# A change to a kernel

A Trainium2 kernel in Tile for eight cores. Each change is traced through the code before it is run; then its result is given, and at the end why.

## The inputs

From the reference program:

~~~python
D_MODEL = 2048
BATCH = 1
SEQ = 512
DEPTH = 1
CHUNK = 64
Q_BLOCK = 128
HEAD_DIM = 64
N_HEADS_DIFF = D_MODEL // (4 * HEAD_DIM)
N_HEADS_SB = D_MODEL // (4 * HEAD_DIM)
N_HEADS_CH = D_MODEL // (4 * HEAD_DIM)
DIFF_WIDTH = N_HEADS_DIFF * 2 * HEAD_DIM
SB_WIDTH = N_HEADS_SB * HEAD_DIM
CH_WIDTH = N_HEADS_CH * HEAD_DIM
MIX_WIDTH = DIFF_WIDTH + SB_WIDTH + CH_WIDTH
QKV_WIDTH = 3 * MIX_WIDTH
LEFT_CHUNKS = 8
BAND = (LEFT_CHUNKS + 1) * CHUNK
MAX_REL = 128
N_REL = (CHUNK - 1) + MAX_REL + 1
D_FF = 5632
CONV_WIDTH = 3
NORM_EPS = 1e-6
SUBLN_EPS = 1e-5
kernel_name = 'hybrid_chunk_causal_diff_sb_band_encoder'
_drawn_inputs = setup_float32
def setup_float32(seed: int = 0) -> dict:
    key = jax.random.key(0)
    ks = jax.random.split(key, 20)
    def nrm(k, shape, scale):
        return jax.random.normal(k, shape, jnp.float32) * scale
    def gain(k, shape):
        return 1.0 + nrm(k, shape, 0.05)
    return {
        'x': nrm(ks[0], (BATCH, SEQ, D_MODEL), 1.0),
        'attn_norm': gain(ks[1], (DEPTH, D_MODEL)),
        'w_qkv': nrm(ks[2], (DEPTH, D_MODEL, QKV_WIDTH), D_MODEL ** -0.5),
        'lambda_q1': nrm(ks[3], (DEPTH, HEAD_DIM), 0.1),
        'lambda_k1': nrm(ks[4], (DEPTH, HEAD_DIM), 0.1),
        'lambda_q2': nrm(ks[5], (DEPTH, HEAD_DIM), 0.1),
        'lambda_k2': nrm(ks[6], (DEPTH, HEAD_DIM), 0.1),
        'diff_subln': gain(ks[7], (DEPTH, 2 * HEAD_DIM)),
        'sb_norm': gain(ks[8], (DEPTH, N_HEADS_SB, HEAD_DIM)),
        'rel_bias': nrm(ks[9], (DEPTH, N_HEADS_CH, N_REL), 0.2),
        'ch_norm': gain(ks[10], (DEPTH, N_HEADS_CH, HEAD_DIM)),
        'w_o': nrm(ks[11], (DEPTH, MIX_WIDTH, D_MODEL), MIX_WIDTH ** -0.5),
        'ffn_norm': gain(ks[12], (DEPTH, D_MODEL)),
        'w_gate': nrm(ks[13], (DEPTH, D_MODEL, D_FF), D_MODEL ** -0.5),
        'w_up': nrm(ks[14], (DEPTH, D_MODEL, D_FF), D_MODEL ** -0.5),
        'conv_w': nrm(ks[15], (DEPTH, CONV_WIDTH, D_FF), CONV_WIDTH ** -0.5),
        'conv_b': nrm(ks[16], (DEPTH, D_FF), 0.02),
        'w_down': nrm(ks[17], (DEPTH, D_FF, D_MODEL), D_FF ** -0.5),
        'final_norm': gain(ks[18], (D_MODEL,)),
    }
def setup_float32(seed=0):
    import zlib
    import numpy as np
    out = dict(_drawn_inputs(seed))
    spreads = {}
    factors = {'lambda_q1': 4.379,
     'lambda_k1': 3.175,
     'lambda_q2': 64.0,
     'sb_norm': 2.939,
     'ch_norm': 2.73,
     'conv_b': 6.856,
     'diff_subln': 4.242,
     'ffn_norm': 3.115}
    for name, (base, spread) in spreads.items():
        noise = np.random.default_rng([zlib.crc32(name.encode()), seed]).standard_normal(out[name].shape)
        drawn = base * np.exp(spread * noise) if base else spread * noise
        out[name] = jnp.asarray(drawn.astype(out[name].dtype))
    for name, factor in factors.items():
        out[name] = (out[name] * factor).astype(out[name].dtype)
    return out
def setup_inputs():
    return {k: jnp.asarray(v).astype(jnp.bfloat16) for k, v in setup_float32(0).items()}
~~~

## The kernel

This version passes the check below. Parts that the changes do not touch are left out, as marked.

~~~python
import numpy as np
import concourse.bass as bass
from concourse import mybir
BF = mybir.dt.bfloat16
F32 = mybir.dt.float32
ACT = mybir.ActivationFunctionType
ALU = mybir.AluOpType
AX = mybir.AxisListType
GROUPS = [list(range(8))]
CORES = ("core_a", "core_b", "hbm")
NEG = -30000.0
def input_shard_spec():
# ... lines 13 to 25 left out
def _alibi_table():
    p = np.arange(128)[:, None]
    j = np.arange(512)[None, :]
    dist = np.abs(p - j + 384).astype(np.float32)
    tab = np.stack([-(2.0 ** (-(h + 1))) * dist for h in range(8)]).astype(np.float32)
# ... lines 31 to 36 stand in the diff
    pid = SP.partition_id()
    pid_g = PL.partition_id()
    out = outs[0][0]
    x = ins["x"][0]
    alibi_dram = nc.inline_tensor(_alibi_table(), name="alibi_table")
    relrow_dram = nc.dram_tensor("relrow_scratch", [1, 640], BF)
    SC.preload_act_table_set("natural_log_exp_and_others")
    P = tc.sbuf_pool(name="persist", bufs=1)
# ... lines 45 to 54 stand in the diff
    wd6 = pp.tile([64, 8, 256], BF, name="wd6")
    ygd = [pp.tile([128, 8, 256], BF, name=f"ygd{h}") for h in range(2)]
    ygs = [pp.tile([128, 8, 256], BF, name=f"ygs{h}") for h in range(2)]
    xg = [[pp.tile([128, 8, 256 + 4 * m], BF, name=f"xg{h}_{m}") for m in range(2)] for h in range(2)]
    x1T = pp.tile([128, 2, 512], BF, name="x1T")
    xsend = [[pp.tile([128, 256 + 4 * m], BF, name=f"xsend{h}_{m}") for m in range(2)] for h in range(2)]
    ph1_cm = tc.sbuf_pool(name="ph1", bufs=1)
    p1 = ph1_cm.__enter__()
    w1 = p1.tile([128, 16, 2, 3, 64], BF, name="w1")
    w2 = p1.tile([128, 16, 3, 128], BF, name="w2")
    wd_flat = wd[:].rearrange("p r t d -> p (r t d)")
    x0 = p1.tile([128, 2, 2048], BF, name="x0")
    xs = [x0[:], wd_flat[:, 0:4096].rearrange("p (b d) -> p b d", b=2)]
    hT = [p1.tile([128, 16, 256], BF, name=f"hT{h}") for h in range(2)]
    xcol = p1.tile([128, 4, 256], BF, name="xcol")
# ... lines 70 to 73 left out
    ident = pp.tile([128, 128], BF, name="ident")
# ... lines 75 to 79 left out
    nones = pp.tile([128, 128], BF, name="nones")
    DVE.memset(nones[:], -1.0)
    negU = pp.tile([128, 128], BF, name="negU")
    PL.affine_select(out=negU[:], in_=nones[:], pattern=[[-1, 128]], compare_op=ALU.is_ge, fill=0.0, base=0, channel_multiplier=1)
    ones_b = pp.tile([128, 128], BF, name="ones_b")
    DVE.memset(ones_b[:], 1.0)
    ones_d = pp.tile([128, 128], BF, name="ones_d")
    DVE.memset(ones_d[:], 1.0 / 128)
    ones_s = pp.tile([128, 128], BF, name="ones_s")
# ... lines 89 to 91 left out
    onec = pp.tile([128, 1], BF, name="onec")
# ... lines 93 to 95 left out
    eps6 = pp.tile([128, 1], F32, name="eps6")
    DVE.memset(eps6[:], 1e-6)
    eps5 = pp.tile([128, 1], F32, name="eps5")
# ... lines 99 to 114 left out
    SC.dma_start(out=grow[:], in_=ins["attn_norm"][0].rearrange("(k p) -> k p", p=128))
    relb = pp.tile([2, 96], BF, name="relb")
    SC.dma_start(out=relb[:], in_=ins["rel_bias"][0, 0].rearrange("(a p) -> a p", p=96))
# ... lines 118 to 124 left out
    alibi = pp.tile([128, 512], BF, name="alibi")
# ... lines 126 to 132 left out
    for i, n in enumerate(("lambda_q1", "lambda_k1", "lambda_q2", "lambda_k2")):
# ... lines 134 to 136 left out
        cv = ins["conv_w"][0, j, :] if j < 3 else ins["conv_b"][0, :]
        PL.dma_start(out=prow[6 + 5 * j:11 + 5 * j, :], in_=cv[0:640].rearrange("(t p) -> t p", p=128))
    PL.dma_start(out=prow[26:29, 0:64], in_=ins["conv_w"][0, :, 640:704])
# ... lines 140 to 146 stand in the diff
    def cw(j, t, m):
        c = 6 + 5 * j + t if t < 5 else 26 + j
        return prm[0:m, c:c + 1]
    prm = pp.tile([128, 32], F32, name="prm")
    neglam = pp.tile([128, 1], F32, name="neglam")
# ... lines 152 to 158 stand in the diff
        lam2 = pp.tile([128, 2, 64], F32, name="lam2")
        l2 = DVE.tensor_tensor(lam2[:], lamv[:, 0:4:2, :], lamv[:, 1:4:2, :], ALU.mult)
        tc.add_manual_dep(l2.ins, after2.ins.name, mybir.DependencyInfo(mybir.DependencyClass.NoSync, mybir.DependencyReason.DATA), reason="order")
        lams = pp.tile([128, 2], F32, name="lams")
        DVE.tensor_reduce(lams[:], lam2[:], AX.X, ALU.add)
        lame = pp.tile([128, 2], F32, name="lame")
        SC.activation(lame[:], lams[:], ACT.Exp)
        DVE.tensor_tensor(neglam[:], lame[:, 1:2], lame[:, 0:1], ALU.subtract)
        DVE.tensor_scalar(neglam[:], neglam[:], -0.2, None, ALU.add)
        DVE.tensor_scalar(gy_f[:, 0:1], prm[:, 2:3], 0.8, None, ALU.mult)
        DVE.tensor_copy(gy_f[:, 1:2], prm[:, 3:4])
    qbc = p1.tile([128, 2, 512], BF, name="qbc")
    qa = p1.tile([128, 2, 512], BF, name="qa")
    for q in (qbc, qa):
        DVE.memset(q[64:128, 0, :], 0.0)
        DVE.memset(q[0:64, 1, :], 0.0)
    kbc = p1.tile([128, 512], BF, name="kbc")
    ka = p1.tile([128, 512], BF, name="ka")
    vbc = p1.tile([128, 4, 2, 64], BF, name="vbc")
    va = p1.tile([128, 4, 128], BF, name="va")
# ... lines 179 to 197 stand in the diff
            SC.activation(wd_flat[:, 4096 + b * 2048:6144 + b * 2048], xs[h][:, b, :], ACT.Square, accum_out=ssq[:, b:b + 1])
# ... lines 199 to 213 stand in the diff
                lq, lk = w2[:, k, 0, :], w2[:, k, 1, :]
            st, sp = k == 0, k == 15
# ... lines 216 to 223 stand in the diff
    def qkv_evac(h, g, qk, vv):
        q, kk, v = (qbc, kbc, vbc) if g == 1 else (qa, ka, va)
        cs = slice(h * 256, h * 256 + 256)
        lo, hi = slice(0, 64), slice(64, 128)
        DVE.scalar_tensor_tensor(q[lo, 0, cs], qk[lo, 0, :], 0.125, rb2[h][lo], ALU.mult, ALU.mult)
        if g == 1:
            DVE.tensor_tensor(kk[lo, cs], qk[hi, 0, :], rb2[h][hi], ALU.mult)
            DVE.scalar_tensor_tensor(q[hi, 1, cs], qk[lo, 1, :], 0.125, rb2[h][lo], ALU.mult, ALU.mult)
            d = DVE.tensor_tensor(kk[hi, cs], qk[hi, 1, :], rb2[h][hi], ALU.mult)
        else:
            DVE.scalar_tensor_tensor(q[hi, 1, cs], qk[hi, 0, :], 0.125, rb2[h][hi], ALU.mult, ALU.mult)
            d = DVE.tensor_tensor(kk[:, cs], qk[:, 1, :], rb2[h][:], ALU.mult)
        for b in range(2):
            o = v[:, 2 * h + b]
            if g == 1:
                o = o.rearrange("p s c -> p (s c)")
# ... lines 240 to 254 stand in the diff
        DVE.memset(relrow[:], 1.0)
        DVE.tensor_copy(relrow[:, 383:575], relp[:])
        DVE.tensor_scalar(relrow[:, 0:383], relrow[:, 0:383], relrow[:, 383:384], None, ALU.mult)
        DVE.tensor_scalar(relrow[:, 575:640], relrow[:, 575:640], relrow[:, 574:575], None, ALU.mult)
        SC.dma_start(out=relrow_dram[:, :], in_=relrow[:])
        band = pp.tile([128, 512], BF, name="band")
        src = relrow_dram[0:1, 0:512]
# ... lines 262 to 327 stand in the diff
        def scores():
            for m, q in enumerate(maps):
                s, j = tiles[m]
                PE.matmul(s[:, j, :], q[:, i * 128:(i + 1) * 128], kk[:, 0:W], start=j == 0, stop=False, skip_group_check=True)
                PE.matmul(s[:, j, :], flipm[:], table[:, 384 - i * 128:512], start=False, stop=True, skip_group_check=True)
                if not joint:
                    DVE.tensor_reduce(negm[:, m:m + 1], s[:, 0, :], AX.X, ALU.max, negate=True)
            if joint:
                DVE.tensor_reduce(negm[:, 0:nm], tiles[0][0][:], AX.X, ALU.max, negate=True)
            for m in range(nm):
                s, j = tiles[m]
                SC.activation(e[:, m, :W], s[:, j, :], ACT.Exp, bias=negm[:, m:m + 1], accum_out=ls[:, m:m + 1])
            rl = p1.tile([128, 2], F32, name=name + "r", tag=name + "r", bufs=2)
            DVE.reciprocal(rl[:, 0:nm], ls[:, 0:nm])
            if nm == 2:
                DVE.tensor_tensor(rl[:, 1:2], rl[:, 1:2], neglam[:], ALU.mult)
            for m in range(nm):
                DVE.tensor_scalar(dg[:, m, :], ident[:], rl[:, m:m + 1], None, ALU.mult)
        def normalise():
            first = True
            for kb in range(i + 1):
                for m in range(nm):
                    PE.matmul(pt[:, kb * 128:(kb + 1) * 128], e[:, m, kb * 128:(kb + 1) * 128], dg[:, m, :], start=first, stop=True, skip_group_check=True)
                    first = False
            if nm == 2:
                DVE.tensor_copy(pts[:, :W], pt)
# ... lines 354 to 400 stand in the diff
        def send(dst, src, sem):
            inc = cc.remote_dma_broadcast_einops(dst[:], src[:], remote_sem=sem, repeat="R p f -> S p R f")
            cc.wait_inc(sem, inc, acquire=[dst[:]])
        class OutProj:
# ... lines 405 to 449 stand in the diff
                tc.add_manual_dep(d.ins, paced[-n].ins.name, mybir.DependencyInfo(mybir.DependencyClass.Sync, mybir.DependencyReason.DATA), reason="pace")
            paced.append(d)
        SP.dma_start(out=xcol[:], in_=x[:, bass.ds(pid * 256, 256)].rearrange("(b p) d -> p b d", p=128))
        wo_d = ins["w_o"][0]
        SP.dma_start(out=wo[:, 0:8, :], in_=wo_d[0:1024, :].rearrange("(r p) d -> p r d", p=128))
        SP.dma_start(out=wo[0:64, 8:16, :], in_=wo_d[1024:1536, :].rearrange("(r p) d -> p r d", p=64))
        SP.dma_start(out=wo[64:128, 8:16, :], in_=wo_d[1536:2048, :].rearrange("(r p) d -> p r d", p=64))
        for c in range(8):
            rows, ks = slice(c * 256, (c + 1) * 256), slice(2 * c, 2 * c + 2)
# ... lines 459 to 533 stand in the diff
    actg = [[p2.tile([128 if t < 5 else 64, 8, 256], BF, name=f"ag{h}_{t}") for t in range(6)] for h in range(2)]
    og = [p2.tile([128, 8, 258], BF, name=f"og{i}") for i in range(4)]
    with tc.collective(replica_groups=GROUPS, shared_outs=[t[:] for a in actg for t in a] + [t[:] for t in og], sems=16) as cc:
        def send2(dst, src, sem):
            inc = cc.remote_dma_broadcast_einops(dst[:], src[:], remote_sem=sem, repeat="R p f -> S p R f")
            cc.wait_inc(sem, inc, acquire=[dst[:]])
        halo = [p2.tile([128, 2], BF, name=f"halo{t}") for t in range(6)]
        def ffn_act(h, t, gu):
            m = 128 if t < 5 else 64
            g = p2.tile([128, 2, 258], BF, name="gs", tag="gs", bufs=3)
# ... lines 544 to 549 left out
            else:
                DVE.tensor_tensor(g[0:64, 0, 2:258], gu[0:64, 0, :], rb2[h][0:64], ALU.mult)
                DVE.tensor_tensor(g[0:64, 1, 2:258], gu[64:128, 0, :], rb2[h][64:128], ALU.mult)
            if h == 0:
                DVE.tensor_copy(halo[t][0:m, :], g[0:m, 0, 256:258])
            c = p2.tile([128, 256], BF, name="cs", tag="cs", bufs=3)
            DVE.tensor_scalar(c[0:m], g[0:m, 0, 2:258], cw(2, t, m), None, ALU.mult)
            DVE.scalar_tensor_tensor(c[0:m], g[0:m, 0, 1:257], cw(1, t, m), c[0:m], ALU.mult, ALU.add)
            DVE.scalar_tensor_tensor(c[0:m], g[0:m, 0, 0:256], cw(0, t, m), c[0:m], ALU.mult, ALU.add)
            s = p2.tile([128, 256], BF, name="ss", tag="ss", bufs=3)
            SC.activation(s[0:m], c[0:m], ACT.Silu, bias=cw(3, t, m))
            a = p2.tile([128, 256], BF, name="as", tag="as", bufs=6)
            DVE.tensor_tensor(a[0:m], s[0:m], g[0:m, 1, 2:258], ALU.mult)
            send2(actg[h][t], a[0:m], cc.sems[h * 6 + t])
# ... lines 564 to 570 stand in the diff
                    PE.matmul(dn[:], actg[h][t][:, r, cs], wd[:, r, t, :], start=first, stop=False)
                    first = False
            for m in range(2):
                PE.matmul(dn[:, m * 128:(m + 1) * 128], x1T[:, m, i * 128:(i + 1) * 128], ident[:], start=False, stop=False, skip_group_check=True)
            for r in range(8):
                PE.matmul(dn[:], actg[h][5][:, r, cs], wd6[:, r, :], start=False, stop=r == 7)
            os_ = p2.tile([128, 258], BF, name="os", tag="os", bufs=2)
            jk = p2.tile([128, 256], BF, name="jk", tag="jk", bufs=2)
            sf = p2.tile([128, 1], F32, name="sf", tag="sf", bufs=2)
            SC.activation(jk[:], dn[:], ACT.Square, accum_out=sf[:])
            DVE.tensor_copy(os_[:, 256:257], sf[:])
            DVE.tensor_tensor(os_[:, 257:258], sf[:], os_[:, 256:257], ALU.subtract)
            DVE.tensor_tensor(os_[:, 0:256], dn[:], gfin[:], ALU.mult)
            send2(og[i], os_, cc.sems[12 + i])
        def final_tile(i):
            st = p2.tile([128, 1], F32, name="fst", tag="fst", bufs=2)
            DVE.tensor_reduce(st[:], og[i][:, :, 256:258], AX.XY, ALU.add)
            DVE.tensor_scalar(st[:], st[:], 1.0 / 2048, 1e-6, ALU.mult, ALU.add)
            PL.tensor_tensor(st[:], st[:], nhalf[:, 0:1], ALU.pow)
            o = p2.tile([128, 8, 256], BF, name="fo", tag="fo", bufs=2)
            DVE.tensor_scalar(o[:, 0:5, :], og[i][:, 0:5, 0:256], st[:], None, ALU.mult)
            SC.activation(o[:, 5:8, :], og[i][:, 5:8, 0:256], ACT.Copy, scale=st[:])
# ... lines 593 to 603 stand in the diff
                if i:
                    final_tile(i - 1)
# ... lines 606 to 609 left out
~~~

## The check

Each version is built for the chip and then run in the instruction-level simulator with its race detector on. The run must end, and the outputs must be finite and agree with the reference within bounds. A version can fail by a data race, a semaphore race, a deadlock, NaN or inf, wrong values, a read of memory that it has not written, or a refusal by the build. The simulator fills memory that was never written with NaN and refuses most reads of bytes that still belong to an earlier tile. Tile gives a tile its slot at its first write; tiles of one tag take their slots in the order in which the code first writes them, while other ready work may be reordered; a deadlock over slots is found when the kernel is built. The race detector takes semaphore waits and drains, with what follows from them, as order. Queue order serves between TensorE's matmuls and transposes, except in the row-tile case below; on another engine it does not order a compute instruction's write after an earlier compute instruction's read, whatever the distance. It also counts as data races, when nothing orders them, two engines on one PSUM bank and 32-partition quadrant, reads included; two matmuls from different row tiles of one tiling mode into one bank and quadrant; and two Pool instructions in which different Q7 cores both read or both write the same 16 partitions, the cores being counted from each operand's start partition. A wait on an engine's compute instruction covers its earlier compute instructions. Most reads of SBUF or PSUM bytes last written under another tensor's name are refused, padding included.

## Change 1, to the kernel above

~~~diff
--- before.py
+++ after.py
@@ -31,6 +31,45 @@
     mask = (j - 384) // 64 > p // 64
     tab = np.where(mask[None], np.float32(NEG), tab)
     return tab.reshape(8 * 128, 512)
+def interleave(chains, banks):
+    now, free, events = 0.0, banks, {}
+    live = [[g, 0.0, next(g)] for g in chains]
+    while live:
+        moved = True
+        while moved:
+            moved = False
+            for c in list(live):
+                while c[2] is not None and c[2][0] != "burst":
+                    kind, arg = c[2][0], c[2][1]
+                    if kind == "wait":
+                        if arg not in events:
+                            break
+                        c[1] = max(c[1], events[arg])
+                    elif kind == "take":
+                        if free < arg:
+                            break
+                        free -= arg
+                        c[1] = max(c[1], now)
+                    elif kind == "give":
+                        free += arg
+                    elif kind == "set":
+                        events[arg] = c[1] + c[2][2]
+                    elif kind == "lat":
+                        c[1] += arg
+                    c[2] = next(c[0], None)
+                    moved = True
+                if c[2] is None:
+                    live.remove(c)
+        ready = [c for c in live if c[2][0] == "burst"]
+        if not ready:
+            assert not live, [c[2] for c in live]
+            break
+        c = next((c for c in ready if c[1] <= now), None) or min(ready, key=lambda c: c[1])
+        now = max(now, c[1]) + c[2][1]
+        c[1] = now
+        c[2] = next(c[0], None)
+        if c[2] is None:
+            live.remove(c)
 def kernel(tc, ins, outs):
     nc = tc.nc
     PE, DVE, SC, PL, SP = nc.tensor, nc.vector, nc.scalar, nc.gpsimd, nc.sync
@@ -45,10 +84,8 @@
     pp = P.__enter__()
     psA_cm = tc.psum_pool(name="ps", bufs=1)
     ps = psA_cm.__enter__()
-    def bankA(shape, dt=F32, name="pa"):
-        return ps.tile(shape, dt, tag="A", bufs=3, name=name)
-    def bankG(shape, dt=F32, name="pg"):
-        return ps.tile(shape, dt, tag="G", bufs=4, name=name)
+    def bank(shape, dt=F32, name="pb"):
+        return ps.tile(shape, dt, tag="bank", bufs=8, name=name)
     wo = pp.tile([128, 16, 256], BF, name="wo")
     wgu = pp.tile([128, 16, 1408], BF, name="wgu")
     wd = pp.tile([128, 8, 5, 256], BF, name="wd")
@@ -140,7 +177,7 @@
     PL.dma_start(out=prow[29:30, 0:64], in_=ins["conv_b"][0:1, 640:704])
     gfin = pp.tile([128, 256], BF, name="gfin")
     PL.dma_start(out=gfin[:], in_=ins["final_norm"].rearrange("(o d) -> o d", o=1).broadcast_to([128, 256]))
-    gcol_p = bankG([128, 16], BF, name="gcol_p")
+    gcol_p = bank([128, 16], BF, name="gcol_p")
     PE.transpose(gcol_p[:], grow[:], ident[0:16, 0:16])
     gcol_f = pp.tile([128, 16], F32, name="gcol_f")
     DVE.tensor_copy(gcol_f[:], gcol_p[:])
@@ -152,7 +189,7 @@
     gy_f = pp.tile([128, 2], F32, name="gy_f")
     gffn_f = prm[:, 4:6]
     def parameters(after, after2):
-        prm_p = bankG([128, 32], BF, name="prm_p")
+        prm_p = bank([128, 32], BF, name="prm_p")
         tp_ = PE.transpose(prm_p[:, 0:31], prow[:], ident[0:31, 0:31])
         tc.add_manual_dep(tp_.ins, after.ins.name, mybir.DependencyInfo(mybir.DependencyClass.NoSync, mybir.DependencyReason.DATA), reason="order")
         DVE.tensor_copy(prm[:, 0:31], prm_p[:, 0:31])
@@ -179,19 +216,21 @@
     rb2 = [pp.tile([128, 256], F32, name=f"rb{h}") for h in range(2)]
     rst = [p1.tile([128, 2], F32, name=f"rst{h}") for h in range(2)]
     def broadcast_rows(pool, r, dst):
-        rh = pool.tile([128, 2], BF, name="rh", tag="rh", bufs=1)
+        rh = pool.tile([128, 2], BF, name="rh", tag="rh", bufs=2)
         DVE.tensor_copy(rh[:], r[:])
-        parts = pool.tile([128, 2, 2], F32, name="rpt", tag="rpt", bufs=1)
+        parts = pool.tile([128, 2, 2], F32, name="rpt", tag="rpt", bufs=2)
         DVE.tensor_copy(parts[:, 0, :], rh[:])
         DVE.tensor_tensor(parts[:, 1, :], r[:], rh[:], ALU.subtract)
         dg = pool.tile([128, 2, 2, 128], BF, name="dgr", tag="dgr", bufs=1)
         for l in range(2):
             for b in range(2):
                 DVE.tensor_scalar(dg[:, l, b, :], ident[:], parts[:, l, b:b + 1], None, ALU.mult)
-        rp = bankG([128, 256], name="rp")
-        for l in range(2):
-            PE.matmul(rp[:], ones_b[:], dg[:, l].rearrange("p b c -> p (b c)"), start=l == 0, stop=l == 1)
-        DVE.tensor_copy(dst[:], rp[:])
+        def finish():
+            rp = bank([128, 256], name="rp")
+            for l in range(2):
+                PE.matmul(rp[:], ones_b[:], dg[:, l].rearrange("p b c -> p (b c)"), start=l == 0, stop=l == 1)
+            DVE.tensor_copy(dst[:], rp[:])
+        return finish
     def rms_x(h):
         ssq = p1.tile([128, 2], F32, name=f"ssq{h}")
         for b in range(2):
@@ -199,15 +238,14 @@
         lg = p1.tile([128, 2], F32, name=f"lg{h}")
         SC.activation(lg[:], ssq[:], ACT.Ln, scale=1.0 / 2048, bias=eps6[:])
         SC.activation(rst[h][:], lg[:], ACT.Exp, scale=-0.5)
-        broadcast_rows(p1, rst[h], rb2[h])
     def transpose_chunk(h, c):
-        tp = bankG([128, 4, 256], BF, name="tp")
+        tp = bank([128, 4, 256], BF, name="tp")
         for j in range(4):
             for b in range(2):
                 PE.transpose(tp[:, j, b * 128:(b + 1) * 128], xs[h][:, b, (4 * c + j) * 128:(4 * c + j + 1) * 128], ident[:])
         DVE.tensor_tensor(hT[h][:, 4 * c:4 * c + 4, :], tp[:], gcol_f[:, 4 * c:4 * c + 4].unsqueeze(2).broadcast_to([128, 4, 256]), ALU.mult)
-    def qk_chunk(h, g, c, qk):
-        for k in range(4 * c, 4 * c + 4):
+    def qk_steps(h, g, ks, qk):
+        for k in ks:
             if g == 1:
                 lq, lk = (w1[:, k, t, 0:2].rearrange("p s c -> p (s c)") for t in range(2))
             else:
@@ -216,8 +254,8 @@
             PE.matmul(qk[:, 0, :], lq, hT[h][:, k, :], start=st, stop=sp, skip_group_check=True)
             last = PE.matmul(qk[:, 1, :], lk, hT[h][:, k, :], start=False, stop=sp, skip_group_check=True)
         return last
-    def v_chunk(h, g, c, vv):
-        for k in range(4 * c, 4 * c + 4):
+    def v_steps(h, g, ks, vv):
+        for k in ks:
             rv = w1[:, k, :, 2, :] if g == 1 else w2[:, k, 2, :]
             for b in range(2):
                 PE.matmul(vv[:, 2 * h + b, :], hT[h][:, k, b * 128:(b + 1) * 128], rv, start=k == 0 and b == 0 and h == 0, stop=k == 15, skip_group_check=True)
@@ -240,15 +278,15 @@
             SC.activation(o, vv[:, 2 * h + b, :], ACT.Copy, scale=rst[h][:, b:b + 1])
         return d
     def qkv_tiles():
-        return bankA([128, 2, 256], name="qk")
+        return bank([128, 2, 256], name="qk")
     def v_tile():
-        return bankA([128, 4, 128], name="vv")
+        return bank([128, 4, 128], name="vv")
     def band_table():
         relc = pp.tile([96, 2], BF, name="relc")
-        relc_p = bankG([96, 2], BF, name="relc_p")
+        relc_p = bank([96, 2], BF, name="relc_p")
         PE.transpose(relc_p[:], relb[:], ident[0:2, 0:2])
         DVE.tensor_copy(relc[:], relc_p[:])
-        relp = bankG([1, 192], name="relp")
+        relp = bank([1, 192], name="relp")
         PE.matmul(relp[:, 0:96], relc[:, 1:2], anti96[:], start=True, stop=True)
         PE.matmul(relp[:, 96:192], relc[:, 0:1], anti96[:], start=False, stop=True, skip_group_check=True)
         relrow = pp.tile([1, 640], BF, name="relrow")
@@ -262,66 +300,70 @@
         SC.dma_start(out=band[:], in_=bass.AP(src.tensor, src.offset, [[1, 128], [1, 512]]))
         PL.memset(band[64:128, 448:512], NEG)
         return band
+    def pv(oT, rows, cols, lhs, rhs, first):
+        PE.matmul(oT[rows, 0, cols], lhs, rhs, start=first, stop=True, skip_group_check=True)
     def stick_breaking(h, oT):
         blocks = [(0, 256), (1, 128)] if h == 0 else [(0, 256), (1, 256), (2, 256), (3, 128)]
         tiles = [blocks[i:i + 2] for i in range(0, len(blocks), 2)]
         where = {}
-        zs, sps = [], []
-        for ti, bl in enumerate(tiles):
-            W = sum(w for _, w in bl)
-            z = bankG([128, W], name="z")
-            off = 0
-            for i, (kb, w) in enumerate(bl):
-                PE.matmul(z[:, off:off + w], kbc[:, kb * 128:(kb + 1) * 128], qbc[:, 0, h * 256 + 256 - w:h * 256 + 256], start=i == 0, stop=True, skip_group_check=True)
-                where[kb] = (ti, off, w)
-                off += w
-            zs.append(z)
-        for ti, bl in enumerate(tiles):
-            W = sum(w for _, w in bl)
-            e = p1.tile([128, 512], F32, name="sbe", tag="sbe", bufs=2)
-            DVE.tensor_scalar(e[:, :W], zs[ti][:], 40.0, None, ALU.min)
-            SC.activation(e[:, :W], e[:, :W], ACT.Exp)
-            SC.activation(e[:, :W], e[:, :W], ACT.Ln, bias=1.0)
-            sp = p1.tile([128, 512], BF, name="sbsp", tag="sbsp", bufs=2)
-            DVE.tensor_tensor(sp[:, :W], zs[ti][:], e[:, :W], ALU.max)
-            sps.append(sp)
+        zs, sps, aas = [], [], []
         def diag_off(kb):
             return where[kb][1] + (128 if kb == 2 * h + 1 and where[kb][2] == 256 else 0)
         def mask(t, kb):
             d = t[:, diag_off(kb):diag_off(kb) + 128]
             PL.affine_select(out=d, in_=d, pattern=[[1, 128]], compare_op=ALU.is_gt, fill=0.0, base=0, channel_multiplier=-1)
-        for kb in (2 * h, 2 * h + 1):
-            mask(sps[where[kb][0]], kb)
-        for kb, w in blocks:
-            ti, off, _ = where[kb]
-            PE.matmul(zs[ti][:, off:off + w], negU[:], sps[ti][:, off:off + w], start=False, stop=True, skip_group_check=True)
-            for kb2, w2_ in blocks[kb + 1:]:
-                t2, o2, _ = where[kb2]
-                PE.matmul(zs[ti][:, off + w - w2_:off + w], nones[:], sps[t2][:, o2:o2 + w2_], start=False, stop=True, skip_group_check=True)
-        aas = []
-        for ti, bl in enumerate(tiles):
-            W = sum(w for _, w in bl)
-            a = p1.tile([128, 512], BF, name="sba", tag="sba", bufs=2)
-            SC.activation(a[:, :W], zs[ti][:], ACT.Exp)
-            aas.append(a)
-        for kb in (2 * h, 2 * h + 1):
-            mask(aas[where[kb][0]], kb)
-        for n, (kb, w) in enumerate(blocks):
-            ti, off, _ = where[kb]
-            PE.matmul(oT[0:64, 256 - w:256], vbc[:, kb, 0, :], aas[ti][:, off:off + w], start=n == 0, stop=n == len(blocks) - 1, skip_group_check=True)
-    def softmax_block(i, maps, table, flipm, kk, name, bank=bankG):
+        def scores():
+            for ti, bl in enumerate(tiles):
+                W = sum(w for _, w in bl)
+                z = bank([128, W], name="z")
+                off = 0
+                for i, (kb, w) in enumerate(bl):
+                    PE.matmul(z[:, off:off + w], kbc[:, kb * 128:(kb + 1) * 128], qbc[:, 0, h * 256 + 256 - w:h * 256 + 256], start=i == 0, stop=True, skip_group_check=True)
+                    where[kb] = (ti, off, w)
+                    off += w
+                zs.append(z)
+            for ti, bl in enumerate(tiles):
+                W = sum(w for _, w in bl)
+                e = p1.tile([128, 512], F32, name="sbe", tag="sbe", bufs=2)
+                DVE.tensor_scalar(e[:, :W], zs[ti][:], 40.0, None, ALU.min)
+                SC.activation(e[:, :W], e[:, :W], ACT.Exp)
+                SC.activation(e[:, :W], e[:, :W], ACT.Ln, bias=1.0)
+                sp = p1.tile([128, 512], BF, name="sbsp", tag="sbsp", bufs=2)
+                DVE.tensor_tensor(sp[:, :W], zs[ti][:], e[:, :W], ALU.max)
+                sps.append(sp)
+            for kb in (2 * h, 2 * h + 1):
+                mask(sps[where[kb][0]], kb)
+        def suffix():
+            for kb, w in blocks:
+                ti, off, _ = where[kb]
+                PE.matmul(zs[ti][:, off:off + w], negU[:], sps[ti][:, off:off + w], start=False, stop=True, skip_group_check=True)
+                for kb2, w2_ in blocks[kb + 1:]:
+                    t2, o2, _ = where[kb2]
+                    PE.matmul(zs[ti][:, off + w - w2_:off + w], nones[:], sps[t2][:, o2:o2 + w2_], start=False, stop=True, skip_group_check=True)
+            for ti, bl in enumerate(tiles):
+                W = sum(w for _, w in bl)
+                a = p1.tile([128, 512], BF, name="sba", tag="sba", bufs=2)
+                SC.activation(a[:, :W], zs[ti][:], ACT.Exp)
+                aas.append(a)
+            for kb in (2 * h, 2 * h + 1):
+                mask(aas[where[kb][0]], kb)
+        def values():
+            for n, (kb, w) in enumerate(blocks):
+                ti, off, _ = where[kb]
+                pv(oT, slice(0, 64), slice(256 - w, 256), vbc[:, kb, 0, :], aas[ti][:, off:off + w], n == 0)
+        return scores, suffix, values
+    def softmax_block(i, maps, table, flipm, kk, name):
         W = (i + 1) * 128
         nm = len(maps)
         negm = p1.tile([128, 2], F32, name=name + "m", tag=name + "m", bufs=2)
         ls = p1.tile([128, 2], F32, name=name + "l", tag=name + "l", bufs=2)
         e = p1.tile([128, nm, 512], BF, name=name + "e", tag=name + "e", bufs=2)
         joint = nm * W <= 512
-        banks = bank if isinstance(bank, (list, tuple)) else [bank] * nm
         if joint:
-            s = banks[0]([128, nm, W], name="s")
+            s = bank([128, nm, W], name="s")
             tiles = [(s, m) for m in range(nm)]
         else:
-            tiles = [(banks[m]([128, 1, W], name="s"), 0) for m in range(nm)]
+            tiles = [(bank([128, 1, W], name="s"), 0) for m in range(nm)]
         pt = tiles[0][0][:].rearrange("p m w -> p (m w)")[:, 0:W]
         dg = p1.tile([128, 2, 128], BF, name=name + "d", tag=name + "d", bufs=2)
         pts = p1.tile([128, 512], BF, name=name + "p", tag=name + "p", bufs=2)
@@ -354,47 +396,52 @@
             else:
                 SC.activation(pts[:, :W], pt, ACT.Copy)
         return scores, normalise, pts
-    def band_attention(h, oT):
-        for i in (2 * h, 2 * h + 1):
+    def attention_block(i, oT, started, diff):
+        if diff:
+            scores, normalise, pts = softmax_block(i, [qa[:, 0, :], qa[:, 1, :]], alibi, ident, ka, "a")
+        else:
             scores, normalise, pts = softmax_block(i, [qbc[:, 1, :]], band, anti, kbc, "c")
-            scores()
-            normalise()
-            o = (i % 2) * 128
+        def values():
+            cols = slice((i % 2) * 128, (i % 2) * 128 + 128)
             for kb in range(i + 1):
-                PE.matmul(oT[64:128, o:o + 128], vbc[:, kb, 1, :], pts[:, kb * 128:(kb + 1) * 128], start=kb == 0 and i % 2 == 0, stop=kb == i, skip_group_check=True)
-    def diff_block(i, oT, bank):
-        scores, normalise, pts = softmax_block(i, [qa[:, 0, :], qa[:, 1, :]], alibi, ident, ka, "a", bank)
-        def values():
-            o = (i % 2) * 128
-            for kb in range(i + 1):
-                PE.matmul(oT[:, o:o + 128], va[:, kb, :], pts[:, kb * 128:(kb + 1) * 128], start=kb == 0 and i % 2 == 0, stop=kb == i, skip_group_check=True)
+                w = pts[:, kb * 128:(kb + 1) * 128]
+                if diff:
+                    pv(oT, slice(0, 128), cols, va[:, kb, :], w, not started)
+                else:
+                    pv(oT, slice(64, 128), cols, vbc[:, kb, 1, :], w, not started)
+                started.append(1)
         return scores, normalise, values
     def head_norm(oT, ones, eps, g, ysend):
         sq = p1.tile([128, 256], BF, name="sq", tag="sq", bufs=2)
-        SC.activation(sq[:], oT[:], ACT.Square)
-        ss = bankG([128, 256], name="ss")
-        PE.matmul(ss[:], ones[:], sq[:], start=True, stop=True)
-        r = p1.tile([128, 256], F32, name="rr", tag="rr", bufs=1)
-        SC.activation(r[:], ss[:], ACT.Ln, bias=eps[:])
-        SC.activation(r[:], r[:], ACT.Exp, scale=-0.5)
-        DVE.scalar_tensor_tensor(ysend[:], oT[:], g, r[:], ALU.mult, ALU.mult)
+        SC.activation(sq[:], oT[:, 0, :], ACT.Square)
+        def finish():
+            ss = oT[:, 1, :]
+            PE.matmul(ss, ones[:], sq[:], start=False, stop=True, skip_group_check=True)
+            r = p1.tile([128, 256], F32, name="rr", tag="rr", bufs=1)
+            SC.activation(r[:], ss, ACT.Ln, bias=eps[:])
+            SC.activation(r[:], r[:], ACT.Exp, scale=-0.5)
+            DVE.scalar_tensor_tensor(ysend[:], oT[:, 0, :], g, r[:], ALU.mult, ALU.mult)
+        return finish
     korder = list(range(0, 16, 2)) + list(range(1, 16, 2))
-    def ffn_matmul(h, t):
-        gu = bankA([128, 2, 256], name="gu")
-        for n, k in enumerate(korder):
+    def ffn_steps(h, t, gu, ns):
+        for n in ns:
+            k = korder[n]
             xk = xg[h][k % 2][:, k // 2, 0:256]
             if t < 5:
                 for i in range(2):
                     PE.matmul(gu[:, i, :], wgu[:, k, i * 768 + t * 128:i * 768 + (t + 1) * 128], xk, start=n == 0 and i == 0, stop=n == 15, skip_group_check=True)
             else:
                 PE.matmul(gu[:, 0, :], wgu[:, k, 640:768], xk, start=n == 0, stop=n == 15)
+    def ffn_matmul(h, t):
+        gu = bank([128, 2, 256], name="gu")
+        ffn_steps(h, t, gu, range(16))
         return gu
     def rms_x1(h, pool):
         st = pool.tile([128, 2], F32, name="st", tag="st", bufs=2)
         DVE.tensor_reduce(st[:], xg[h][1][:, :, 256:260].rearrange("p r (l b) -> p b r l", b=2), AX.XY, ALU.add)
         DVE.tensor_scalar(st[:], st[:], 1.0 / 2048, 1e-6, ALU.mult, ALU.add)
         PL.tensor_tensor(st[:], st[:], nhalf[:], ALU.pow)
-        broadcast_rows(pool, st, rb2[h])
+        return broadcast_rows(pool, st, rb2[h])
     ys_d = [p1.tile([128, 256], BF, name=f"ysd{h}") for h in range(2)]
     ys_s = [p1.tile([128, 256], BF, name=f"yss{h}") for h in range(2)]
     with tc.collective(replica_groups=GROUPS, shared_outs=[t[:] for t in ygd + ygs + xg[0] + xg[1]], sems=8) as cc:
@@ -405,45 +452,50 @@
             def __init__(self, h):
                 self.h = h
                 self.sq = p1.tile([128, 2, 256], BF, name="sqx", tag="sqx", bufs=1)
-                self.xo = [bankG([128, 256], name="xo") for _ in range(2)]
+                self.xo = [bank([128, 2, 256], name="xo") for _ in range(2)]
             def residual(self, m):
                 for b in range(2):
-                    PE.matmul(self.xo[m][:, b * 128:(b + 1) * 128], xcol[:, 2 * self.h + b, m * 128:(m + 1) * 128], ident[:], start=b == 0, stop=False, skip_group_check=True)
-            def heads(self, m, diff):
+                    PE.matmul(self.xo[m][:, 0, b * 128:(b + 1) * 128], xcol[:, 2 * self.h + b, m * 128:(m + 1) * 128], ident[:], start=b == 0, stop=False, skip_group_check=True)
+            def heads(self, m, diff, rs):
                 src, base = (ygd, 0) if diff else (ygs, 8)
-                for r in range(8):
-                    PE.matmul(self.xo[m][:], wo[:, base + r, m * 128:(m + 1) * 128], src[self.h][:, r, :], start=False, stop=diff and r == 7, skip_group_check=True)
+                for r in rs:
+                    PE.matmul(self.xo[m][:, 0, :], wo[:, base + r, m * 128:(m + 1) * 128], src[self.h][:, r, :], start=False, stop=diff and r == 7, skip_group_check=True)
             def done(self, m):
-                h, xo = self.h, self.xo[m]
-                DVE.tensor_scalar(xsend[h][m][:, 0:256], xo[:], gffn_f[:, m:m + 1], None, ALU.mult)
+                h, xo = self.h, self.xo[m][:, 0, :]
+                DVE.tensor_scalar(xsend[h][m][:, 0:256], xo, gffn_f[:, m:m + 1], None, ALU.mult)
                 if m == 0:
                     send(xg[h][0], xsend[h][0], cc.sems[4 + 2 * h])
-                SC.activation(self.sq[:, m, :], xo[:], ACT.Square)
-                SC.activation(x1T[:, m, h * 256:h * 256 + 256], xo[:], ACT.Copy)
+                SC.activation(self.sq[:, m, :], xo, ACT.Square)
+                SC.activation(x1T[:, m, h * 256:h * 256 + 256], xo, ACT.Copy)
             def sumsq(self):
                 h = self.h
-                s1 = bankG([128, 2], name="s1")
+                s1 = self.xo[0][:, 1, 0:2]
                 for m in range(2):
                     for b in range(2):
-                        PE.matmul(s1[:, b:b + 1], self.sq[:, m, b * 128:(b + 1) * 128], onec[:], start=b == 0 and m == 0, stop=m == 1, skip_group_check=True)
-                DVE.tensor_copy(xsend[h][1][:, 256:258], s1[:])
-                DVE.tensor_tensor(xsend[h][1][:, 258:260], s1[:], xsend[h][1][:, 256:258], ALU.subtract)
+                        PE.matmul(s1[:, b:b + 1], self.sq[:, m, b * 128:(b + 1) * 128], onec[:], start=False, stop=m == 1, skip_group_check=True)
+                DVE.tensor_copy(xsend[h][1][:, 256:258], s1)
+                DVE.tensor_tensor(xsend[h][1][:, 258:260], s1, xsend[h][1][:, 256:258], ALU.subtract)
                 send(xg[h][1], xsend[h][1], cc.sems[5 + 2 * h])
         qk1, qk3, vv1 = qkv_tiles(), qkv_tiles(), v_tile()
-        transpose_chunk(0, 0)
-        transpose_chunk(1, 0)
-        band = band_table()
-        for c in range(1, 4):
-            transpose_chunk(0, c)
-            transpose_chunk(1, c)
-        rms_x(0)
-        rms_x(1)
-        for c in range(4):
-            qk_chunk(0, 1, c, qk1)
-            last = qk_chunk(1, 1, c, qk3)
-            v_chunk(0, 1, c, vv1)
-            v_chunk(1, 1, c, vv1)
-        qkv_evac(0, 1, qk1, vv1)
+        with tc.manual_schedule(engines={mybir.EngineType.PE, mybir.EngineType.DVE}):
+            transpose_chunk(0, 0)
+            transpose_chunk(1, 0)
+            band = band_table()
+            for c in range(1, 4):
+                transpose_chunk(0, c)
+                transpose_chunk(1, c)
+            rms_x(0)
+            rms_x(1)
+            for c in range(4):
+                ks = range(4 * c, 4 * c + 4)
+                qk_steps(0, 1, ks, qk1)
+                last = qk_steps(1, 1, ks, qk3)
+                v_steps(0, 1, ks, vv1)
+                v_steps(1, 1, ks, vv1)
+            for f in [broadcast_rows(p1, rst[h], rb2[h]) for h in range(2)]:
+                f()
+            qkv_evac(0, 1, qk1, vv1)
+            parameters(last, qkv_evac(1, 1, qk3, vv1))
         paced = []
         def pace(d, n=3):
             if len(paced) >= n:
@@ -459,75 +511,134 @@
             pace(SP.dma_start(out=wgu[:, ks, 0:704], in_=ins["w_gate"][0, rows, :].rearrange("(k p) f -> p k f", p=128)))
             pace(SP.dma_start(out=wgu[:, ks, 768:1408], in_=ins["w_up"][0, rows, 0:640].rearrange("(k p) f -> p k f", p=128)))
             pace(SP.dma_start(out=wgu[:, ks, 704:768], in_=ins["w_up"][0, rows, 640:704].rearrange("(k p) f -> p k f", p=128)))
-        oTd = [None, None]
-        oTs = [None, None]
-        def attention_sc(h):
-            oTs[h] = bankG([128, 256], name="oTs")
-            stick_breaking(h, oTs[h])
-            band_attention(h, oTs[h])
-            head_norm(oTs[h], ones_s, eps6, gy_f[:, 1:2], ys_s[h])
-            send(ygs[h], ys_s[h], cc.sems[2 * h])
-        def attention_d(h):
-            oTd[h] = ps.tile([128, 256], F32, tag="T", bufs=1, name="oTd")
-            for i in (2 * h, 2 * h + 1):
-                for step in diff_block(i, oTd[h], bankA):
-                    step()
-            head_norm(oTd[h], ones_d, eps5, gy_f[:, 0:1], ys_d[h])
-            send(ygd[h], ys_d[h], cc.sems[2 * h + 1])
-        parameters(last, qkv_evac(1, 1, qk3, vv1))
-        attention_sc(0)
         wdd = ins["w_down"][0].rearrange("(r f) d -> r f d", r=8)
         for r in range(8):
             pace(SP.dma_start(out=wd[:, r], in_=wdd[r, 0:640, :].rearrange("(t p) d -> p t d", p=128)))
         pace(SP.dma_start(out=wd6[:], in_=wdd[:, 640:704, :].rearrange("r p d -> p r d")))
-        attention_sc(1)
-        qk2, vv2 = qkv_tiles(), v_tile()
-        for c in range(4):
-            qk_chunk(0, 2, c, qk2)
-        for c in range(4):
-            v_chunk(0, 2, c, vv2)
-        qkv_evac(0, 2, qk2, vv2)
-        attention_d(0)
-        qk4 = qkv_tiles()
-        for c in range(4):
-            qk_chunk(1, 2, c, qk4)
-            v_chunk(1, 2, c, vv2)
-        qkv_evac(1, 2, qk4, vv2)
+        oTs, oTd, gus = {}, {}, {}
+        starts = {("s", 0): [], ("s", 1): [], ("d", 0): [], ("d", 1): []}
+        def sb_chain(h):
+            nz = h + 1
+            yield "take", nz + 1
+            oTs[h] = bank([128, 2, 256], name="oTs")
+            scores, suffix, values = stick_breaking(h, oTs[h])
+            yield "set", f"oTs{h}", 0.0
+            yield "burst", 0.2 * nz
+            scores()
+            yield "lat", 3.2 + 0.8 * nz
+            yield "burst", 0.4 * nz
+            suffix()
+            yield "lat", 1.2 + 0.6 * nz
+            yield "burst", 0.3 * nz
+            values()
+            yield "give", nz
+            yield "set", f"sb{h}", 0.0
+        def softmax_chain(i, diff):
+            h = i // 2
+            nb = 2 if diff and i >= 2 else 1
+            yield "wait", f"qa{h}" if diff else f"oTs{h}"
+            if diff and i % 2:
+                yield "wait", f"oTd{h}"
+            yield "take", nb + (diff and i % 2 == 0)
+            if diff and i % 2 == 0:
+                oTd[h] = bank([128, 2, 256], name="oTd")
+                yield "set", f"oTd{h}", 0.0
+            oT = oTd[h] if diff else oTs[h]
+            scores, normalise, values = attention_block(i, oT, starts["d" if diff else "s", h], diff)
+            yield "burst", (0.14 * (i + 1)) * (1 + diff)
+            scores()
+            yield "lat", 1.9 + 0.2 * i + diff * (0.6 + 0.3 * i)
+            yield "burst", 0.066 * (i + 1) * (1 + diff)
+            normalise()
+            yield "lat", 0.7 + 0.1 * i
+            yield "burst", 0.066 * (i + 1)
+            values()
+            yield "give", nb
+            yield "set", f"{'d' if diff else 'c'}{i}", 0.0
+        def norm_chain(h, diff):
+            for e in ([f"d{2 * h}", f"d{2 * h + 1}"] if diff else [f"sb{h}", f"c{2 * h}", f"c{2 * h + 1}"]):
+                yield "wait", e
+            if diff:
+                f = head_norm(oTd[h], ones_d, eps5, gy_f[:, 0:1], ys_d[h])
+            else:
+                f = head_norm(oTs[h], ones_s, eps6, gy_f[:, 1:2], ys_s[h])
+            yield "lat", 0.9
+            yield "burst", 0.14
+            f()
+            if diff:
+                send(ygd[h], ys_d[h], cc.sems[2 * h + 1])
+            else:
+                send(ygs[h], ys_s[h], cc.sems[2 * h])
+            yield "set", f"yg{'d' if diff else 's'}{h}", 5.2
+            yield "lat", 1.8
+            yield "give", 1
+        vshared = {}
+        def qkv_chain(h):
+            if h == 0:
+                yield "take", 2
+                vshared[0] = v_tile()
+            else:
+                yield "wait", "qkv0"
+                yield "take", 1
+            qk, vv = qkv_tiles(), vshared[0]
+            for k in range(16):
+                yield "burst", 0.4
+                qk_steps(h, 2, [k], qk)
+                v_steps(h, 2, [k], vv)
+            qkv_evac(h, 2, qk, vv)
+            yield "set", f"qkv{h}", 0.0
+            yield "set", f"qa{h}", 1.6
+            yield "lat", 1.6
+            yield "give", 1 + h
+        def out_chain(h):
+            if h:
+                yield "wait", "x1T0"
+            yield "wait", f"ygs{h}"
+            yield "take", 2
+            o = OutProj(h)
+            for m in range(2):
+                yield "burst", 0.14
+                o.residual(m)
+                for j in range(2):
+                    yield "burst", 0.53
+                    o.heads(m, False, range(4 * j, 4 * j + 4))
+            yield "wait", f"ygd{h}"
+            for m in range(2):
+                for j in range(2):
+                    yield "burst", 0.53
+                    o.heads(m, True, range(4 * j, 4 * j + 4))
+                o.done(m)
+                yield "set", f"x{h}_{m}", 4.2 + 1.2 * m
+            yield "set", f"x1T{h}", 0.0
+            yield "lat", 1.2
+            yield "burst", 0.06
+            o.sumsq()
+            yield "lat", 0.5
+            yield "give", 2
+        def ffn_chain(t):
+            yield "wait", "x0_0"
+            yield "take", 1
+            gus[t] = bank([128, 2, 256], name="gu")
+            for n in range(16):
+                if n == 8:
+                    yield "wait", "x0_1"
+                yield "burst", 0.27
+                ffn_steps(0, t, gus[t], [n])
+        def rms_chain():
+            yield "wait", "x0_1"
+            yield "take", 1
+            f = rms_x1(0, p1)
+            yield "lat", 2.8
+            yield "burst", 0.27
+            f()
+            yield "give", 1
+        chains = [norm_chain(0, False), norm_chain(0, True), norm_chain(1, False), norm_chain(1, True), rms_chain(),
+                  sb_chain(0), softmax_chain(0, False), softmax_chain(1, False), sb_chain(1),
+                  softmax_chain(0, True), softmax_chain(1, True), softmax_chain(2, True), softmax_chain(3, True),
+                  softmax_chain(2, False), softmax_chain(3, False),
+                  qkv_chain(0), qkv_chain(1), out_chain(0), out_chain(1), ffn_chain(0), ffn_chain(1)]
         with tc.manual_schedule(engines={mybir.EngineType.PE}):
-            oTd[1] = ps.tile([128, 256], F32, tag="T", bufs=1, name="oTd")
-            o0 = OutProj(0)
-            for m in range(2):
-                o0.residual(m)
-            o0.heads(0, False)
-            sc2, nm2, vl2 = diff_block(2, oTd[1], [bankA, bankA])
-            sc3, nm3, vl3 = diff_block(3, oTd[1], [bankA, bankG])
-            sc2()
-            sc3()
-            o0.heads(1, False)
-            nm2()
-            o0.heads(0, True)
-            o0.done(0)
-            vl2()
-            nm3()
-            o0.heads(1, True)
-            o0.done(1)
-            vl3()
-            o0.sumsq()
-            o1 = OutProj(1)
-            for m in range(2):
-                o1.residual(m)
-            o1.heads(0, False)
-            head_norm(oTd[1], ones_d, eps5, gy_f[:, 0:1], ys_d[1])
-            send(ygd[1], ys_d[1], cc.sems[3])
-            o1.heads(1, False)
-            gus = [ffn_matmul(0, 0)]
-            rms_x1(0, p1)
-            o1.heads(0, True)
-            o1.done(0)
-            o1.heads(1, True)
-            o1.done(1)
-            gus.append(ffn_matmul(0, 1))
-            o1.sumsq()
+            interleave(chains, 8)
     ph1_cm.__exit__(None, None, None)
     ph2_cm = tc.sbuf_pool(name="ph2", bufs=1, reuse_waits="tile")
     p2 = ph2_cm.__enter__()
@@ -564,7 +675,7 @@
         def down_tile(i):
             h, b = i // 2, i % 2
             cs = slice(b * 128, b * 128 + 128)
-            dn = bankA([128, 256], name="dn")
+            dn = bank([128, 256], name="dn")
             first = True
             for t in range(5):
                 for r in range(8):
@@ -593,11 +704,14 @@
             SP.dma_start(out=out[i * 128:(i + 1) * 128, :], in_=o[:].rearrange("p r d -> p (r d)"))
         with tc.manual_schedule():
             tiles = [(h, t) for h in range(2) for t in range(6)]
+            gus = [gus[0], gus[1]]
             for n, ht in enumerate(tiles):
+                if n == 2:
+                    finish_rms = rms_x1(1, p2)
+                if n == 3:
+                    finish_rms()
                 if n + 2 < len(tiles):
                     gus.append(ffn_matmul(*tiles[n + 2]))
-                if n == 2:
-                    rms_x1(1, p2)
                 ffn_act(*ht, gus[n])
             for i in range(4):
                 down_tile(i)
~~~

### Trace

1. Hunks in order.
 - `interleave` is new. It is a build-time list scheduler over generators with a bank count and events.
 - `bankA`, `bankG` and tag `T` (3+4+1 slots) become one tag `bank`, `bufs=8`.
 - `gcol_p`, `prm_p`, `tp`, `qk`, `vv`, `relc_p`, `relp`, `rp` and `dn` move to that tag.
 - `broadcast_rows` returns `finish`; `rh` and `rpt` go to 2 slots and `dgr` stays at 1.
 - qk, v and ffn work is split into single k steps.
 - `stick_breaking` and the softmax blocks are split into stages; oT becomes `[128, 2, 256]`, with `ss` in its second half.
 - `s1` moves into `xo[0][:, 1, 0:2]`, with `start=False`.
 - The first phase runs under `manual_schedule` for PE and DVE, attention under one for PE only; the wd loads are traced earlier.
 - In phase 2, `rms_x1` runs at n=2 and `finish_rms` at n=3.

2. PSUM space. Eight slots of one bank are 8 × 2 KiB = 16 KiB, all of PSUM. `[128, 2, 256]` F32 is 2048 B, exactly one bank. No printed tile exceeds it.

3. `dgr` with one slot. The list comprehension runs `broadcast_rows` for h=0 and h=1 before either `f()`. Does DVE wait for ever at the second dg? The DVE order is dg0, rh1, parts1, dg1, rp copy 0, rp copy 1. dg1 needs dg0 released, and dg0's last reader is f0's matmul on PE. That matmul needs only dg0 and a bank. Banks held then are qk1, qk3 and vv1; each tp is freed by an earlier DVE multiply. PE reaches it without dg1, so the cycle does not form. `rh` and `rpt` each have two slots.

4. `parameters(last, qkv_evac(1, 1, qk3, vv1))` inside the manual block. `last` precedes `tp_` on PE, and the returned `d` precedes `l2` on DVE, so both manual edges agree with the order.

5. Written bits for `ss`. The Trainium skill's PSUM page says a `first_mm` matmul clears the bits of the whole 2 KiB bank on the quadrants it writes, and a later matmul overwrites where the bit is clear. For oTs, rows 0:64 get a start at n=0 and rows 64:128 get one from the first traced band block. For oTd, the first traced block starts on all rows. Columns 256:512 are then clear in all four quadrants, so `PE.matmul(ss, ..., start=False` overwrites. `started.append(1)` leaves one start per group; the second block's columns are clear as well. No start comes after a partial sum on the same rows.

6. Written bits for `s1`. `residual` starts at b==0 on xo[0], clearing columns 256:258. In `sumsq`, m=0 overwrites each column and m=1 adds. The result is correct. SC reads `xo` and PE writes `s1` in one bank of one tensor, which Tile orders.

7. Does an event precede its instruction? `out_chain` yields `set x0_1` after `done(1)`, but `xg[0][1]` is sent in `sumsq()`, one burst later. `rms_chain` waits for `x0_1`, takes one bank, and on the next advance runs `rms_x1(0, p1)` at once, since only bursts obey time. With a free bank it would trace a read of `xg[0][1]` before its writer. The bank count must therefore be run.

8. Run of `interleave`, first part. Takes: sb0 2, c0 1, c1 1, sb1 3, c2 1: free 0. Bursts end: sb0 0.20, c0 0.34, c1 0.62, sb1 1.02, c2 1.44. c0 values end at 3.07, its bank goes to c3. c1 values end at 3.78 and c2's at 5.08: free 2, qkv0 takes both. sb0 values end at 6.98 (free 1). Norm s0 ends at 8.18 (free 2) and sets ygs0 to 13.38; out0 takes both.

9. Middle part. c3 gives at 8.84, sb1 gives 2 at 9.84, norm s1 gives 1 at 11.18: free 4. qkv0 ends at 13.98: free 5. qkv1 takes 1, d0 2, d1 1: free 1. d0 gives at 19.42 and d1 at 20.61: free 3. qkv1 ends at 21.82 and gives 2: free 5. d2 takes 3, d3 2: free 0. Norm d0 ends at 21.95: free 1, ygd0 27.15.

10. Last part. d2 scores end at 24.66 and d3's at 25.78. out0 runs ygd heads from 27.15; `done(0)` comes at 28.21 and ffn0 takes the last bank: free 0. d2 normalise ends at 28.61, its values ready at 29.51. out0 ends at 29.67 and sets `x0_1`. Held: d2 2, d3 2, oTd1, out0 2, ffn0, which is 8, so rms cannot take. d2 values end at 29.87 and give 2. In that pass rms has already been visited with free 0, and out1, later in the list, takes both. d3 normalise ends at 30.40, its values ready at 31.40. out1 runs 30.54, then 31.07. Now out0's sumsq, ready at 30.87, runs and ends at 31.13. It gives 2; ffn1 takes 1, then rms takes 1. So `rms_x1` is traced after `send(xg[h][1], ...)`. The suspicion closes, by order of the list and 0.33 of model time.

11. The other early reader, `ffn_chain` at n=8, is timed to 35.07, after sumsq. n below 8 reads even k, thus `xg[0][0]`, sent in `done(0)` before its event is set.

12. Slots of `bank` on the real machine. Each tile lives within its take and give, and its accessors are traced before the give, so PE in trace order never needs a bank freed by a later PE instruction. At the end only the two gu tiles stay live into phase 2.

13. SBUF tags across chains. c0, c1 and c2 scores precede normalise c0, and `ce` and `cd` have two slots; c2's exp waits for PE's normalise c0. PE meets that before normalise c2 (2.31 against 3.98), and SC and DVE are not manual there. sb1's second `sbsp` waits for suffix 0 (4.60, before 6.68). Its second `sba` waits for values 0 (6.98, before 9.84). `sqx` of out1 is written after sumsq 0. Each wait resolves earlier on PE.

14. Other moves. wd loads traced earlier overwrite `xs[1]` and the Square scratch after their traced readers. Operands stay legal: each DVE instruction has one PSUM tensor input. `rb2[1]` is rewritten at n=3 and first needed at n=6, while its last old reader is the qkv evacuation. `gus = [gus[0], gus[1]]` matches tiles (0,0) and (0,1).

15. Weighing. The riskiest new access is `rms_x1(0, p1)` reading `xg[0][1]` on an event set before the send. It is closed by `yield "take", 1` with free 0 until sumsq's give. The remaining risk lies in `dgr` and the crossed tags. The forecast is a pass.

Verdict before the run: it passes the check (chance of passing: 70 in 100).

### Result

The version read memory that it had not written, or went out of bounds.

~~~text
concourse.bass_interp.WorkerFailure: Worker process crashed during simulation: 1 (exit code 1), 3 (exit code 1), 4 (exit code 1), 5 (exit code 1), 7 (exit code 1), 8 (exit code 1)
Worker 1 raised RuntimeError: Attempt to read data for sbuf tensor xg0_1_114 (id: 15) accessed memory that's uninitialized
(The other workers' errors are in this exception's `raised`, and on stderr.)
~~~

## Trying a fix

The message names `xg0_1`, that is `xg[0][1]`, on worker 1. Only `o.sumsq()` sends it, but `out_chain` sets `x0_1` after `done(1)`. Recounting `interleave`: d1's values become ready one rounding unit after 20.89, so a qkv1 burst goes first. d1 ends at 21.422, norm d0 at 22.632, and `ygd0` is 27.832. `done(0)` is traced at 29.288; ffn0 takes the last bank. d2 gives 2 at 30.016 and ffn1 takes 1. `done(1)` follows at 31.074 with one bank free: out1 needs 2, so `rms_chain` takes it and traces `rms_x1(0, p1)` before the send; sumsq is ready only at 32.274. The added `set` line is at fault. The event must follow `sumsq`, which also covers the other waiter, `ffn_chain` at n=8. A changed bank count would leave the order to chance.

~~~diff
--- before.py
+++ after.py
@@ -609,9 +609,11 @@
                     o.heads(m, True, range(4 * j, 4 * j + 4))
                 o.done(m)
-                yield "set", f"x{h}_{m}", 4.2 + 1.2 * m
+                if m == 0:
+                    yield "set", f"x{h}_0", 4.2
             yield "set", f"x1T{h}", 0.0
             yield "lat", 1.2
             yield "burst", 0.06
             o.sumsq()
+            yield "set", f"x{h}_1", 4.2
             yield "lat", 0.5
             yield "give", 2
~~~

Both readers of `xg[0][1]` now wait for an event set after its send, whatever the bank count. The generators still finish: d3 gives 2 at 31.808, out1 takes 2 of the 3 free banks, and sumsq ends at 32.538 and gives 2, after which rms takes 1. No wait forms a cycle and the total stays at 8. The other events follow their writers. A second fault in values or slots later in the run could still be hidden. Chance of passing: 77 in 100.

The patched version passed the check.

The run confirms that setting `x{h}_1` after `o.sumsq()` removes the read before the send and that the build and values hold; the patched version was not run on a chip. The patch cures the fault: the event now follows the send that it stands for. All of change 1's interleaving stays; only `rms_chain` and the odd-k half of `ffn_chain` now wait for `sumsq` to be traced. No other printed event that is waited for precedes its instruction.

## Why change 1 failed

The deciding rule is that `cc.wait_inc` by default executes nothing, and of this core's reads and writes of the buffers in `acquire=` only the later ones wait for the count. A read traced before `send` does not wait for that count. Before the change, `rms_x1(0, p1)` stood in the code after `o0.sumsq()`. A chip would be harmed too: nothing orders the read after the peers' writes, so the row scale could come from old bytes.

The trace in hindsight. Step 7 asked the right question; steps 9 and 10 closed it with wrong numbers. Step 9 has "d1 at 20.61". Recounted, block 1's normalise ends at 20.09 and its values are ready near 20.89, level with the end of a qkv burst. Adding `0.7 + 0.1 * i` once rounds up, while adding the two 0.4 bursts rounds down each time. Decimals alone would call it a tie and give a pass.

Norm d0 then ends at 22.63, not 21.95, because block 1 gives later and two `out_chain(0)` bursts precede it. `ygd0` is 27.83, not 27.15. So d2's values run before `done(1)`, and step 10's "out1, later in the list, takes both" is false: `x1T0` is unset and ffn1 takes a bank. Its free count of 0 at `done(1)` is 1, so its conclusion that `rms_x1` is traced after the send, and step 15's that the access is closed, are false too. Step 11's 35.07 falls with these numbers, since `x0_1` is due at 36.47, but its order holds: ffn0 is ready for its first burst only at 33.49, after sumsq.

Steps 10 and 15 let a bank count guard a data order, with a margin of 0.33. The printed `"set"` before `o.sumsq()` already showed that nothing tied the event to the send.

To carry over. When a build-time scheduler decides the trace order of sends and reads, check that each event is set after the code that traces the send it stands for; where the order rests only on a count of free banks or on model times, it holds only if an exact recount of the scheduler, rounding included, gives it.
